# A change to a kernel

A Trainium2 kernel in raw Bass. Each change is traced through the code before it is run; then its result is given, and at the end why.

## The inputs

From the reference program:

~~~python
D_MODEL = 2048
BATCH = 1
SEQ = 256
DEPTH = 2
N_MIXERS = 2
HEAD_DIM = 128
MIX_WIDTH = D_MODEL
N_MEM_HEADS = 4
N_MIX_HEADS = (MIX_WIDTH - N_MEM_HEADS * HEAD_DIM) // HEAD_DIM
N_KV_GROUPS = 2
HEADS_PER_GROUP = N_MIX_HEADS // N_KV_GROUPS
N_MEM = 256
Q_BLOCK = 128
CMP_LEN = 32
CMP_STRIDE = 16
CMP_HIDDEN = 2 * HEAD_DIM
SEL_BLOCK = 64
N_SEL = 16
WINDOW = 512
N_BRANCH = 3
D_FF = 5632
CONV_WIDTH = 3
ROPE_THETA = 10000.0
NORM_EPS = 1e-6
SB_COLS = 3 * N_MIX_HEADS * HEAD_DIM + N_MEM_HEADS * HEAD_DIM
NSA_COLS = (N_MIX_HEADS * HEAD_DIM + 6 * N_KV_GROUPS * HEAD_DIM
            + N_BRANCH * N_MIX_HEADS + N_MEM_HEADS * HEAD_DIM)
kernel_name = "hybrid_stickbreak_nsa_memory_convffn"
_drawn_inputs = setup_inputs
def setup_inputs(seed: int = 0) -> dict:
    key = jax.random.key(seed)
    ks = jax.random.split(key, 16)
    f32 = jnp.float32
    n_sb = len(range(0, DEPTH, N_MIXERS))
    n_nsa = len(range(1, DEPTH, N_MIXERS))
    def normal(k, shape, scale):
        return jax.random.normal(k, shape, f32) * scale
    positions = (jax.random.randint(ks[2], (BATCH, 1), 0, 4096, dtype=jnp.int32)
                 + jnp.arange(SEQ, dtype=jnp.int32)[None, :])
    return {
        "x": normal(ks[0], (BATCH, SEQ, D_MODEL), 1.0),
        "mem": normal(ks[1], (BATCH, N_MEM, D_MODEL), 1.0),
        "positions": positions,
        "norm_g": 1.0 + normal(ks[3], (DEPTH, 5, D_MODEL), 0.05),
        "w_in_sb": normal(ks[4], (n_sb, D_MODEL, SB_COLS), D_MODEL ** -0.5),
        "w_in_nsa": normal(ks[5], (n_nsa, D_MODEL, NSA_COLS), D_MODEL ** -0.5),
        "cmp_pe": normal(ks[6], (n_nsa, 2, CMP_LEN, HEAD_DIM), 0.1),
        "cmp_w1": normal(ks[7], (n_nsa, 2, CMP_LEN * HEAD_DIM, CMP_HIDDEN), (CMP_LEN * HEAD_DIM) ** -0.5),
        "cmp_w2": normal(ks[8], (n_nsa, 2, CMP_HIDDEN, HEAD_DIM), CMP_HIDDEN ** -0.5),
        "w_mem_kv": normal(ks[9], (DEPTH, D_MODEL, 2 * N_MEM_HEADS * HEAD_DIM), D_MODEL ** -0.5),
        "w_o": normal(ks[10], (DEPTH, MIX_WIDTH, D_MODEL), MIX_WIDTH ** -0.5),
        "w_ffn_gate": normal(ks[11], (DEPTH, D_MODEL, D_FF), D_MODEL ** -0.5),
        "w_ffn_up": normal(ks[12], (DEPTH, D_MODEL, D_FF), D_MODEL ** -0.5),
        "ffn_conv_w": normal(ks[13], (DEPTH, CONV_WIDTH, D_FF), CONV_WIDTH ** -0.5),
        "ffn_conv_b": normal(ks[14], (DEPTH, D_FF), 0.01),
        "w_ffn_down": normal(ks[15], (DEPTH, D_FF, D_MODEL), D_FF ** -0.5),
    }
def setup_inputs(seed=0):
    import zlib
    import numpy as np
    out = dict(_drawn_inputs(seed))
    spreads = {}
    factors = {'ffn_conv_b': 7.036}
    for name, (base, spread) in spreads.items():
        noise = np.random.default_rng([zlib.crc32(name.encode()), seed]).standard_normal(out[name].shape)
        drawn = base * np.exp(spread * noise) if base else spread * noise
        out[name] = __import__('jax').numpy.asarray(drawn.astype(out[name].dtype))
    for name, factor in factors.items():
        out[name] = (out[name] * factor).astype(out[name].dtype)
    return out
~~~

## The kernel

This version passes the check below. Parts that the changes do not touch are left out, as marked.

~~~python
import itertools
from contextlib import ExitStack
import numpy as np
import concourse.bass as bass
from concourse import mybir
F32 = mybir.dt.float32
F32R = mybir.dt.float32r
BF16 = mybir.dt.bfloat16
I32 = mybir.dt.int32
ACT = mybir.ActivationFunctionType
ALU = mybir.AluOpType
AX_X = mybir.AxisListType.X
P = 128
T = 256
D = 2048
# ... lines 16 to 18 left out
W = 512
# ... lines 20 to 22 left out
NC = T // CMP_STRIDE - 1
# ... lines 24 to 27 left out
RING = 4
# ... lines 29 to 32 left out
C_IDENT, C_NEGL, C_NEGONES, C_FREQ = 0, P, 2 * P, 3 * P
C_SEL = 3 * P + P // 2
C_ONES, C_EPS, C_HALFPI = (C_SEL + 2 * NC + k for k in (0, 2, 3))
# ... lines 36 to 39 left out
class Chunk:
    def __init__(self, name, w, ci, x, banks, kts=range(0, DT, 2), kind="wide", gate=None):
        self.name, self.w, self.ci, self.x, self.banks = name, w, ci, x, banks
        self.kts, self.kind, self.gate = list(kts), kind, gate
        self.ticks = []
    @property
    def last(self):
# ... lines 47 to 49 left out
        self.pieces, self.chunks = [], {}
# ... lines 51 to 54 left out
        self.chunks[c.name] = c
# ... lines 56 to 62 left out
    def at(self, name, p=-1, off=0):
        return self.chunks[name].ticks[p] + off
    def do(self, tick, step, *args, on):
        for e in on.split():
            self.steps[e].setdefault(tick, []).append((step, args))
def schedule():
# ... lines 69 to 87 left out
    def ffn(l):
# ... lines 89 to 91 left out
        for c in range(4):
            s.run(s.chunk(f"d{l}{c}", f"down{l}", c, "mid", (0, 1) if c % 2 == 0 else (2, 3), kts=range(0, FT, 2),
                          gate=("mid", l) if c == 0 else None))
# ... lines 95 to 122 left out
    at, do = s.at, s.do
    def stage(name, turn, dest, banks=(6, 7), rope=0, scale="h"):
        k = len(s.staged)
        s.staged.append((name, banks, dest, rope, scale))
        do(at(name), "evac", k, on="act")
        if rope:
            for part in range(rope):
                do(at(name, off=part), "rope", k, part, on="dve")
        do(turn, "turn", k, on="pe")
        if dest != "ffn":
            do(turn, "turned", k, on="dve")
    def keep(name, dest, scale="h"):
        k = len(s.direct)
        s.direct.append((name, dest, scale))
# ... lines 137 to 143 stand in the diff
        if not feeds:
# ... lines 145 to 156 stand in the diff
            do(last + feeds[7] - 3 + c, "xsq", k + 1, c, on="act")
        do(last + feeds[7] + 1, "rx", k + 1, on="act dve")
        if k % 2 == 0:
            do(last + feeds[7] + 3, "rxturn", k + 1, on="pe dve")
    for j in range(8):
        do(2 * j - 3, "feed_mem", 0, j, on="act dve")
    for q in range(4):
        do(4 * q - 1, "mem_square", q, on="act dve")
    do(12, "msum", on="pe act dve")
    for q, t in enumerate((1, 2, 5, 9)):
# ... lines 167 to 172 left out
    stage("mem0k", at("qm0", 3), "km", scale="m")
# ... lines 174 to 258 left out
PLAN = schedule()
def build(nc, A):
    with ExitStack() as ctx:
        def sb(name, shape, dt=F32, stack=ctx):
            return stack.enter_context(nc.sbuf_tensor(name, shape, dt))
        def sem(name):
            return ctx.enter_context(nc.semaphore(name))
# ... lines 266 to 276 left out
        hi = [sb(f"hi{k}", [P, 2 * W], F32R) for k in range(RING)]
        lo = [sb(f"lo{k}", [P, 2 * W], F32R) for k in range(RING)]
# ... lines 279 to 285 left out
        mf = sb("mf", [P, 2, W])
# ... lines 287 to 289 left out
        ss, xs = sb("ss", [P, 2, 4]), sb("xs", [P, 2, 4])
        tot, xtot, root, rpost, rx, rxp, rmem, nrx = (sb(n, [P, 2]) for n in (
# ... lines 292 to 319 left out
        ang, red, tmp = region(shadow + [("v1_d", [P, 2, W], F32), ("cos_d", [P, 2, P], F32), ("sin_d", [P, 2, P], F32),
# ... lines 321 to 325 left out
        rows = [row0, row_h, row2, row_h]
        operand = {"h": h, "amem": amem, "o": o, "mid": mid}
        B = [ctx.enter_context(nc.psum_tensor(f"bank{b}", [P, W], F32)) for b in range(8)]
        landed = [sem(f"landed{k}") for k in range(RING)]
        hi_done, lo_done, piece_done = sem("hi_done"), sem("lo_done"), sem("piece_done")
        staged, roped = sem("staged"), sem("roped")
        turned, copied, kept = sem("turned"), sem("copied"), sem("kept")
        xturned, xhi_done, h_done = sem("xturned"), sem("xhi_done"), sem("h_done")
        mhi_done, mlo_done = sem("mhi_done"), sem("mlo_done")
        msq_act, msq_done, msum_done, mroot_done, rmem_done = (sem(n) for n in (
# ... lines 336 to 341 stand in the diff
        s_taps, s_shift, mturned = sem("s_taps"), sem("s_shift"), sem("mturned")
        rxp_ready, rxp_done = sem("rxp_ready"), sem("rxp_done")
        midhi_done, mid_done = sem("midhi_done"), sem("mid_done")
        ms_ready, mb_ready, me_ready, mp_ready, mt_ready, mpt_ready, mv_ready, mo_done = (sem(n) for n in (
            "ms_ready", "mb_ready", "me_ready", "mp_ready", "mt_ready", "mpt_ready", "mv_ready", "mo_done"))
        z_ready, abs_ready, ln_ready, sp_ready, c_ready, a_ready = (sem(n) for n in (
            "z_ready", "abs_ready", "ln_ready", "sp_ready", "c_ready", "a_ready"))
        neg_done = sem("neg_done")
        pv_ready, ho_done = sem("pv_ready"), sem("ho_done")
        ns_ready, nb0_ready, nb1_ready, ne0_ready, ne1_ready, np_ready, nt_ready, npt_act, npt_dve = (sem(n) for n in (
            "ns_ready", "nb0_ready", "nb1_ready", "ne0_ready", "ne1_ready", "np_ready", "nt_ready", "npt_act", "npt_dve"))
        gt_done, gtT_done, gexp_done, g_done = sem("gt_done"), sem("gtT_done"), sem("gexp_done"), sem("g_done")
        win_done, blkhi_done, blk_done = sem("win_done"), sem("blkhi_done"), sem("blk_done")
        hid_evac, hidT_done, hexp_done, hs_done = sem("hid_evac"), sem("hidT_done"), sem("hexp_done"), sem("hs_done")
        cmpm_done, cmp_done = sem("cmpm_done"), sem("cmp_done")
        ang_done, sin_done, cos_done, trig_done = sem("ang_done"), sem("sin_done"), sem("cos_done"), sem("trig_done")
        s_gains, s_small, s_x = sem("s_gains"), sem("s_small"), [sem(f"s_x{t}") for t in range(2)]
        s_mem = [sem(f"s_mem{q}") for q in range(4)]
        s_first, s_first_mem, warm_set = sem("s_first"), sem("s_first_mem"), sem("warm_set")
        first_whi, first_wlo, first_mhi, first_mlo = (sem(n) for n in ("first_whi", "first_wlo", "first_mhi", "first_mlo"))
        s_row, s_l1, s_out = sem("s_row"), sem("s_l1"), sem("s_out")
        act_step, dve_step, pool_step = sem("act_step"), sem("dve_step"), sem("pool_step")
        ident = cst[:, C_IDENT:C_IDENT + P]
        identb, stick_mask = msk[:, M_IDENT:M_IDENT + P], msk[:, M_STICK:M_STICK + P]
        causal_mask = msk[:, M_CAUSAL:M_CAUSAL + P]
        def col(c):
            return cst[:, c:c + 1]
# ... lines 369 to 375 stand in the diff
        COPIED = [k for k, v in enumerate(PLAN.staged) if v[2] != "ffn"]
        FFN = [k for k, v in enumerate(PLAN.staged) if v[2] == "ffn"]
        def kv_piece(c, p):
            return A[c.w][c.ci] if c.kind == "gates" else A[c.w][c.ci, c.kts[p] // (4 if c.kind == "cmp" else 2)]
        def size(c):
            return DT * 3 * HEADS if c.kind == "gates" else 2 * W
        def steps(engine, tick):
            return PLAN.steps[engine].get(tick, ())
        def half(t):
            return slice(t * P, (t + 1) * P)
        def scale_of(scale):
            return {"m": rmem, "h": rx, "p": rxp}[scale]
        def by_parity(f, a):
            return a.rearrange("p (m j) -> p j m", j=2) if f % 2 else a
        def ordered(f, a):
            return a.rearrange("p (j m) -> p j m", j=2) if f % 2 else a
        def feed_of(c):
            return 1 + (c.last >= PLAN.at("g0.0")) + (c.last >= PLAN.at("kcvc")) + (c.last >= PLAN.at("g1.0"))
        block = ctx.enter_context(nc.Block())
        @block.sync
        def _(sp_):
            def load(n):
                c, p = PLAN.pieces[n]
                k = n % RING
                if n == 0:
                    sp_.dma_start(raw[0][:, 0:W], kv_piece(c, p)[:, 0:W]).then_inc(s_first, 16)
                    sp_.dma_start(memT[:, 0:2, :], A["memT"][:, 0:2, :]).then_inc(s_first_mem, 16)
                    sp_.dma_start(raw[0][:, W:2 * W], kv_piece(c, p)[:, W:2 * W]).then_inc(landed[0], 16)
                    return
                if n >= RING:
                    sp_.wait_ge(lo_done, n - RING + 1)
                sp_.dma_start(raw[k][:, 0:size(c)], kv_piece(c, p)).then_inc(landed[k], 16)
            def load_mem(l, q):
                if l:
                    sp_.wait_ge(mf_done, 2 * PAIRS)
                    sp_.wait_ge(piece_done, PLAN.at(f"u0.{PAIRS - 1}") + 1)
# ... lines 412 to 415 left out
            def gain_row(k):
                if k in (1, 3):
                    sp_.wait_ge(piece_done, PLAN.at(f"u{k // 2}.{PAIRS - 1}") + 1)
                elif k == 2:
                    sp_.wait_ge(roped, PARTS[ROPED[-1]])
                sp_.dma_start(rows[k][:], A["post_gains"][k]).then_inc(s_row, 16)
            def small1():
                sp_.wait_ge(piece_done, PLAN.at("d03") + 1)
# ... lines 424 to 426 left out
            def taps_row(n, part):
# ... lines 428 to 430 left out
                else:
                    sp_.wait_ge(y_gain, 8 * (2 * l + 1))
# ... lines 433 to 445 left out
            for t in range(2):
                for c in range(4):
                    sp_.wait_ge(x_new, 8 * 3 + 4 * t + c + 1)
                    sp_.dma_start(A["out"][:, t, c * W:(c + 1) * W], x[:, t, c * W:(c + 1) * W]).then_inc(s_out, 16)
            sp_.wait_ge(s_out, 16 * 8)
        @block.tensor
        def _(pe_):
            mm, tr = nc.tensor.matmul, nc.tensor.transpose
            bank_read = {}
            def take(b, by, value):
                if b in bank_read:
                    pe_.wait_ge(*bank_read[b])
                bank_read[b] = (by, value)
            def add(out, lhsT, rhs, first=False, last=True):
                return mm(out, lhsT, rhs, start=first, stop=last, skip_group_check=True)
            where_staged = {v[0]: k for k, v in enumerate(PLAN.staged)}
            where_kept = {v[0]: k for k, v in enumerate(PLAN.direct)}
            def take_banks(c):
                for t, b in enumerate(c.banks):
                    if c.name in where_staged:
                        take(b, staged, 2 * where_staged[c.name] + t + 1)
                    elif c.name in where_kept:
# ... lines 468 to 474 stand in the diff
                kt0 = c.kts[p]
                if n == 0:
                    pe_.wait_ge(first_wlo, 1)
                    pe_.wait_ge(first_mlo, 1)
                elif c.gate and c.gate[0] == "m":
                    pe_.wait_ge(mlo_done, 8 * c.gate[1] + p + 1)
                elif c.gate and c.gate[0] == "h":
                    pe_.wait_ge(h_done, 8 * c.gate[1] + p + 1)
                elif c.gate and c.gate[0] == "mid":
                    pe_.wait_ge(mid_done, FT // 2 * c.gate[1] + p + 1)
                elif c.gate and kt0 < HEADS:
                    pe_.wait_ge(ho_done, HEADS * c.gate[1] + kt0 + 2)
                elif c.gate:
                    pe_.wait_ge(mo_done, MEM_HEADS * c.gate[1] + kt0 - HEADS + 2)
                k, u = n % RING, operand[c.x]
                for q in range(2):
                    w_hi, w_lo = (w[k][:, q * W:(q + 1) * W] for w in (hi, lo))
                    first, last = p == 0 and q == 0, p == len(c.kts) - 1 and q == 1
                    if (n, q) == (0, 1):
                        pe_.wait_ge(lo_done, 1)
                        pe_.wait_ge(mlo_done, 1)
                    for t in range(2):
                        out, kt = B[c.banks[t]][:, :], kt0 + q
                        add(out, u[:, kt, 0, half(t)], w_hi, first, False)
                        add(out, u[:, kt, 0, half(t)], w_lo, False, False)
                        m = add(out, u[:, kt, 1, half(t)], w_hi, False, last)
                m.then_inc(piece_done, 1)
            def apart(c, p, n):
                u = operand[c.x]
                def tile(t, n, p):
                    k = n % RING
                    for q in range(2):
                        w_hi, w_lo = (w[k][:, q * W:(q + 1) * W] for w in (hi, lo))
                        out, kt = B[c.banks[t]][:, :], c.kts[p] + q
                        add(out, u[:, kt, 0, half(t)], w_hi, False, False)
# ... lines 510 to 521 stand in the diff
                out = B[b][0:3 * HEADS, 0:T]
                for kt in range(DT):
                    at = slice(kt * 3 * HEADS, (kt + 1) * 3 * HEADS)
                    add(out, hi[k][:, at], h[:, kt, 0, :], kt == 0, False)
                    add(out, hi[k][:, at], h[:, kt, 1, :], False, False)
                    m = add(out, lo[k][:, at], h[:, kt, 0, :], False, kt == DT - 1)
                m.then_inc(piece_done, 1)
            def compress(c, p, n):
                b, k = c.banks[0], n % RING
                if p == 0:
                    take(b, hid_evac, c.ci + 1)
                    pe_.wait_ge(blk_done, c.ci + 1)
                out = B[b][0:4 * NC, 0:T]
                for q in range(4):
                    at = slice(q * T, (q + 1) * T)
                    add(out, blk[c.ci][:, 4 * p + q, :], hi[k][:, at], p == 0 and q == 0, False)
                    m = add(out, blk[c.ci][:, 4 * p + q, :], lo[k][:, at], False, p == 7 and q == 3)
                m.then_inc(piece_done, 1)
            def msum():
                take(4, mroot_done, 1)
# ... lines 542 to 546 left out
                                cst[:, C_ONES:C_ONES + 2], t == 0 and j == 0)
                m.then_inc(msum_done, 1)
            def turnx(f, j):
                if (f, j) == (0, 0):
                    pe_.wait_ge(s_small, SMALL)
                    pe_.wait_ge(s_x[0], 16)
                    pe_.wait_ge(s_x[1], 16)
                if f:
                    pe_.wait_ge(x_new, 8 * (f - 1) + (j + 1 if j < 2 else j // 2 * 2 + 2))
                b = 6 + j % 2
                take(b, h_done, 8 * f + j + 1)
                for q in range(2):
                    for t in range(2):
                        kt = 2 * j + q
                        m = tr(B[b][:, q * T + t * P:q * T + (t + 1) * P], x[:, t, kt * P:(kt + 1) * P], ident)
                m.then_inc(xturned, 1)
            def turn(k):
                name, banks, dest, rope, _ = PLAN.staged[k]
                if rope:
                    pe_.wait_ge(roped, PARTS[k])
                else:
                    pe_.wait_ge(staged, 2 * k + 2)
                for i, b in enumerate(banks):
                    take(b, copied, 2 * COPIED.index(k) + i + 1)
                    for q in range(2):
                        for t in range(2):
                            at = (2 * i + q) * P
                            m = tr(B[b][:, q * T + t * P:q * T + (t + 1) * P], st[:, k % 2, t, at:at + P], ident)
                    m.then_inc(turned, 1)
            def turnmid(n):
                pe_.wait_ge(mf_done, 2 * n + 2)
                for b in range(2):
                    take(4 + b, mid_done, 2 * n + b + 1)
# ... lines 580 to 593 left out
            def memA(g):
# ... lines 595 to 600 left out
            def memB(g):
# ... lines 602 to 607 left out
            def memC(g):
# ... lines 609 to 615 left out
            def stickA(hd):
# ... lines 617 to 685 left out
            def nsaB(hd):
                pe_.wait_ge(np_ready, hd + 1)
                for b, by in ((0, npt_act), (1, npt_dve)):
                    X = B[6 + b]
# ... lines 690 to 693 left out
                    tr(X[0:NC, 3 * P:4 * P], psc[:, b, 0:NC], ident).then_inc(nt_ready, 1)
            def nsaC(hd):
# ... lines 696 to 703 left out
                for b, pt in enumerate((pts, ptw)):
                    at = slice((2 * b + g) * P, (2 * b + g + 1) * P)
                    add(O[:, 0:T], v1[:, 0, at], pt[:, 0:T], b == 0, False)
                    add(O[:, P:T], v1[:, 1, at], pt[:, T:T + P], False, False)
                for b, pt in enumerate((pts, ptw)):
                    m = add(O[:, half(b)], vcmp[0:NC, g, :], pt[0:NC, 3 * P:4 * P], False, b == 1)
                m.then_inc(pv_ready, 1)
            kinds = {"wide": wide, "gates": gates, "cmp": compress}
            does = {"msum": msum, "turnx": turnx, "turn": turn, "turnmid": turnmid, "rxturn": rxturn, "memA": memA, "memB": memB, "memC": memC,
                    "stickA": stickA, "stickB": stickB, "stickC": stickC, "gatesT": gatesT, "hidT": hidT, "cmp": cmp,
                    "nsaA": nsaA, "nsaB": nsaB, "nsaC": nsaC}
            for n, (c, p) in enumerate(PLAN.pieces):
                if n:
# ... lines 717 to 722 stand in the diff
                    does[step](*args)
        @block.scalar
        def _(act_):
            act = nc.scalar.activation
            done = [0]
            def finish(ins):
# ... lines 729 to 733 left out
            act(guard[:, 7:8], guard[:, 6:7], ACT.Copy)
            def first_pieces():
                act_.wait_ge(s_first, 16)
                act(hi[0][:, 0:W], raw[0][:, 0:W], ACT.Copy).then_inc(first_whi, 1)
                act_.wait_ge(s_gains, 16)
                act_.wait_ge(s_first_mem, 16)
                act(amem[:, 0, 0, :], memT[:, 0, :], ACT.Copy, scale=gains[:, 0, 2, 0:1]).then_inc(first_mhi, 1)
                act_.wait_ge(landed[0], 16)
                act(hi[0][:, W:2 * W], raw[0][:, W:2 * W], ACT.Copy).then_inc(hi_done, 1)
                act(amem[:, 1, 0, :], memT[:, 1, :], ACT.Copy, scale=gains[:, 0, 2, 1:2]).then_inc(mhi_done, 1)
            def round_piece(n):
# ... lines 745 to 748 left out
                act_.wait_ge(landed[k], 16 * (n // RING + 1))
                if n >= RING:
                    act_.wait_ge(piece_done, n - RING + 1)
                act(hi[k][:, 0:w], raw[k][:, 0:w], ACT.Copy).then_inc(hi_done, 1)
            def feed_mem(l, j):
# ... lines 754 to 757 left out
                if l:
                    act_.wait_ge(piece_done, PLAN.at("d03", 7) + 1)
                for q in range(2):
                    kt = 2 * j + q
                    m = act(amem[:, kt, 0, :], quarters[l][j // 2][:, kt % 4, :], ACT.Copy,
                            scale=gains[:, l, 2, kt:kt + 1])
                m.then_inc(mhi_done, 1)
            def mem_square(q):
# ... lines 766 to 768 left out
                act(msq[:, min(q, 1), :], quarters[0][q].rearrange("p k t -> p (k t)"), ACT.Square).then_inc(msq_act, 1)
            def msum():
                act_.wait_ge(s_small, SMALL)
                act(neg[:], cst[:, C_NEGL:C_NEGL + 2 * P], ACT.Copy).then_inc(neg_done, 1)
                act_.wait_ge(msum_done, 1)
                act(root[:], B[4][:, 0:4].rearrange("p (t o) -> p t o", o=2)[:, :, 0], ACT.Sqrt, bias=col(C_EPS),
                    scale=1.0 / D).then_inc(mroot_done, 1)
            def turnx(f, j):
                l, g = FEED_GAIN[f]
                if f == 2:
                    act_.wait_ge(mlo_done, 16)
                act_.wait_ge(xturned, 8 * f + j + 1)
                for q in range(2):
# ... lines 782 to 787 stand in the diff
                    for t in range(2):
                        act_.wait_ge(s_x[t], 16)
                else:
                    act_.wait_ge(x_new, 8 * (f - 1) + 2 * c + 2)
                for t in range(2):
                    if c:
                        act_.wait_ge(x_sq, 8 * f + 2 * (c - 1) + t + 1)
                    act(mf[:, t, :], x[:, t, c * W:(c + 1) * W], ACT.Square, accum_out=xs[:, t, c:c + 1])\
                        .then_inc(x_sq, 1)
            def rx_root(f):
                act_.wait_ge(xtot_done, f + 1)
                act(root[:], xtot[:], ACT.Sqrt, bias=col(C_EPS), scale=1.0 / D).then_inc(root_x, 1)
            def evac(k):
                name, _, _, _, scale = PLAN.staged[k]
                c = PLAN.chunks[name]
                if scale == "m":
# ... lines 804 to 810 left out
                act_.wait_ge(piece_done, c.last + 1)
# ... lines 812 to 814 left out
            def keep(k):
                name, dest, scale = PLAN.direct[k]
# ... lines 817 to 820 left out
                if scale == "m":
# ... lines 822 to 824 left out
                act_.wait_ge(piece_done, c.last + 1)
                for t in range(2):
                    act(to[:, t, :], B[c.banks[t]][:, :], ACT.Copy, scale=scale_of(scale)[:, t:t + 1])\
                        .then_inc(kept, 1)
            def ychunk(k, i):
                c = PLAN.chunks["od"[k % 2] + f"{k // 2}{i}"]
                n = 4 * k + i
                if i:
                    act_.wait_ge(y_sq, 2 * n)
                act_.wait_ge(piece_done, c.last + 1)
# ... lines 835 to 860 stand in the diff
            def memA(g):
                act_.wait_ge(mb_ready, g + 1)
                for t in range(2):
                    act(pm[:, t, :], B[4][:, t * T:(t + 1) * T], ACT.Exp, bias=nb[:, t:t + 1], scale=SCALE,
                        accum_out=sums[:, t:t + 1]).then_inc(me_ready, 1)
            def memB(g):
                act_.wait_ge(mt_ready, g + 1)
                act(ptm[:].rearrange("p a t -> p (a t)"), B[6][:, :], ACT.Copy).then_inc(mpt_ready, 1)
            def stickA(hd):
                act_.wait_ge(z_ready, hd + 1)
                act(ab[:], B[4][:, 0:384], ACT.Abs, scale=SCALE).then_inc(abs_ready, 1)
                act_.wait_ge(abs_ready, hd + 1)
                finish(act(ab[:], ab[:], ACT.Exp, scale=-1.0))
                act(ab[:], ab[:], ACT.Ln, bias=1.0).then_inc(ln_ready, 1)
            def stickB(hd):
                act_.wait_ge(c_ready, hd + 1)
                act(aw[:], B[4][:, 0:384], ACT.Exp, scale=SCALE).then_inc(a_ready, 1)
# ... lines 878 to 881 left out
            def midhi(n):
                l, i = divmod(n, PAIRS)
                for b in range(2):
                    act_.wait_ge(mturned, 2 * n + b + 1)
                    kt = 4 * i + 2 * b
                    act(mid[:, kt:kt + 2, 0, :], B[4 + b][:, :].rearrange("p (q t) -> p q t", q=2), ACT.Copy)\
                        .then_inc(midhi_done, 1)
            def angles():
# ... lines 890 to 892 left out
                for k in range(2):
                    act(cosf[:, :, k * P // 2:(k + 1) * P // 2], tmp[:].rearrange("p (t f) -> p t f", t=2), ACT.Sin,
                        scale=-1.0, bias=col(C_HALFPI)).then_inc(cos_done, 1)
            def gates():
                act_.wait_ge(piece_done, PLAN.at("gates") + 1)
                act(gt[0:3 * HEADS, :], B[4][0:3 * HEADS, 0:T], ACT.Copy).then_inc(gt_done, 1)
# ... lines 899 to 904 left out
            def windows(k):
                act_.wait_ge(win_done, k + 1)
                act(blk[k][:, :, 0:2 * NC], blkf[k][:], ACT.Copy).then_inc(blkhi_done, 1)
            def hidden(k):
                act_.wait_ge(piece_done, PLAN.at(f"cmp{k}") + 1)
                act(hidp[0:4 * NC, :], B[5 - k][0:4 * NC, 0:T], ACT.Copy).then_inc(hid_evac, 1)
            def hidT(k):
                act_.wait_ge(hidT_done, k + 1)
                act(ehid[:, 0, :], B[5 - k][:, 0:4 * NC], ACT.Exp, scale=-1.0).then_inc(hexp_done, 1)
            def nsaA(hd):
# ... lines 915 to 918 left out
                for k, (dst, src) in enumerate(first):
                    m = act(dst, src, ACT.Exp, bias=nb[:, k:k + 1], scale=SCALE, accum_out=sums[:, k:k + 1])
                m.then_inc(ne0_ready, 1)
                act_.wait_ge(nb1_ready, hd + 1)
                for b in range(2):
                    m = act(ps1[:, b, :], S1[:, b * T:(b + 1) * T], ACT.Exp, bias=nb[:, 4 + b:5 + b], scale=SCALE,
                            accum_out=sums[:, 4 + b:5 + b])
                m.then_inc(ne1_ready, 1)
            def nsaB(hd):
# ... lines 928 to 934 stand in the diff
            for n in range(-LEAD, TICKS):
                if n + LEAD < TICKS:
                    round_piece(n + LEAD)
                if n == 1:
                    for t in range(2):
                        act_.dma_start(x[:, t, :], A["x"][:, t, :]).then_inc(s_x[t], 16)
# ... lines 941 to 943 left out
        def _(dve):
            tt, ts, stt = nc.vector.tensor_tensor, nc.vector.tensor_scalar, nc.vector.scalar_tensor_tensor
# ... lines 946 to 955 left out
            def first_pieces():
                dve.wait_ge(first_whi, 1)
                tt(lo[0][:, 0:W], raw[0][:, 0:W], hi[0][:, 0:W].bitcast(F32), ALU.subtract).then_inc(first_wlo, 1)
# ... lines 959 to 962 left out
                tt(lo[0][:, W:2 * W], raw[0][:, W:2 * W], hi[0][:, W:2 * W].bitcast(F32), ALU.subtract).then_inc(lo_done, 1)
                dve.wait_ge(mhi_done, 1)
                memory_rest(1).then_inc(mlo_done, 1)
            def split_piece(n):
# ... lines 967 to 971 left out
                tt(lo[k][:, 0:w], raw[k][:, 0:w], hi[k][:, 0:w].bitcast(F32), ALU.subtract).then_inc(lo_done, 1)
            def feed_mem(l, j):
# ... lines 974 to 976 left out
                for q in range(2):
                    kt = 2 * j + q
                    m = stt(amem[:, kt, 1, :], quarters[l][j // 2][:, kt % 4, :], gains[:, l, 2, kt:kt + 1],
                            amem[:, kt, 0, :].bitcast(F32), ALU.mult, ALU.subtract)
                m.then_inc(mlo_done, 1)
            def mem_square(q):
                if q:
                    dve.wait_ge(msq_act, q + 1)
                    tt(msq[:, 0, :], msq[:, 0, :], msq[:, 1, :], ALU.add).then_inc(msq_done, 1)
            def msum():
                dve.wait_ge(mroot_done, 1)
# ... lines 988 to 998 stand in the diff
                nc.vector.reduce_sum(xtot[:], xs[:], AX_X).then_inc(xtot_done, 1)
                dve.wait_ge(root_x, f + 1)
                nc.vector.reciprocal(rx[:], root[:]).then_inc(rx_done, 1)
                if f == 2:
                    dve.wait_ge(rx_done, f + 1)
                    ts(nrx[:], rx[:], -1.0, None, ALU.mult).then_inc(g_done, 1)
            def turned_copy(k):
                name, banks, dest, rope, _ = PLAN.staged[k]
                for i, b in enumerate(banks):
                    dve.wait_ge(turned, 2 * COPIED.index(k) + i + 1)
                    two = slice(2 * i, 2 * i + 2)
# ... lines 1010 to 1013 left out
            def rope(k, part):
# ... lines 1015 to 1024 left out
                tt(a, u, c, ALU.mult)
                tt(b[:, :, 0:m], u[:, :, m:P], s_[:, :, 0:m], ALU.mult)
                finish(tt(b[:, :, m:P], u[:, :, 0:m], s_[:, :, m:P], ALU.mult))
                tt(u, a, b, ALU.add).then_inc(roped, 1)
            def ychunk(k, i):
                c = PLAN.chunks["od"[k % 2] + f"{k // 2}{i}"]
                n = 4 * k + i
                if i == 0:
                    dve.wait_ge(s_row, 16 * (k + 1))
                row = rows[k][:, i * W:(i + 1) * W]
                dve.wait_ge(piece_done, c.last + 1)
                tt(y[:, i, 1, :], B[c.banks[1]][:, :], row, ALU.mult).then_inc(y_gain, 1)
                dve.wait_ge(y_sq, 2 * n + 1)
                tt(y[:, i, 0, :], B[c.banks[0]][:, :], row, ALU.mult).then_inc(y_gain, 1)
# ... lines 1039 to 1064 stand in the diff
                            m = stt(x[:, t, part], y[:, 0, t, part], rpost[:, t:t + 1], x[:, t, part], ALU.mult, ALU.add)
                        m.then_inc(x_new, 1)
                    return
                for t in range(2):
                    dve.wait_ge(y_scaled, 6 * k + 2 * (c - 1) + t + 1)
                    at = x[:, t, c * W:(c + 1) * W]
                    tt(at, at, y[:, c, t, :], ALU.add).then_inc(x_new, 1)
            def memA(g):
                dve.wait_ge(ms_ready, g + 1)
                finish(nc.vector.reduce_max(mxs[:, 0:2], B[4][:].rearrange("p (t m) -> p t m", t=2), AX_X))
                ts(nb[:, 0:2], mxs[:, 0:2], -SCALE, None, ALU.mult).then_inc(mb_ready, 1)
                dve.wait_ge(me_ready, 2 * g + 2)
                finish(nc.vector.reciprocal(rs[:, 0:2], sums[:, 0:2]))
                for t in range(2):
                    m = ts(pm[:, t, :], pm[:, t, :], rs[:, t:t + 1], None, ALU.mult)
                m.then_inc(mp_ready, 1)
            def split_out(k, src, by):
                finish(ts(o[:, k, 0, :], src, 1.0, None, ALU.mult))
                tt(o[:, k, 1, :], src, o[:, k, 0, :].bitcast(F32), ALU.subtract).then_inc(by, 1)
            def memC(g):
                dve.wait_ge(mv_ready, g + 1)
                split_out(HEADS + g % MEM_HEADS, B[5][:, 0:T], mo_done)
            def stickA(hd):
# ... lines 1088 to 1092 left out
                tt(spl[:], rl[:], sph[:].bitcast(F32), ALU.subtract).then_inc(sp_ready, 1)
# ... lines 1094 to 1096 left out
            def conv(n, part):
# ... lines 1098 to 1103 left out
                if part == 0:
                    dve.wait_ge(staged, 2 * k + 2)
                    dve.wait_ge(s_taps, 32 * (n + 1))
                    tt(cv[:], g, row[2], ALU.mult).then_inc(conv_step, 1)
                elif part == 1:
                    after(1)
                    tt(cv[:], cv[:], row[3], ALU.add).then_inc(conv_step, 1)
                elif part == 2:
                    tt(mf[:, 1, :], g[:, 0, :], taps[:, 1, :], ALU.mult).then_inc(conv_step, 1)
                    after(3)
                    tt(cv[:, 1, :], cv[:, 1, :], mf[:, 1, :], ALU.add).then_inc(conv_step, 1)
                elif part == 3:
                    dve.wait_ge(s_shift, 48 * (n + 1))
                    tt(mf[:, 0, :], later[:, 1, :], taps[:, 1, :], ALU.mult).then_inc(conv_step, 1)
                    after(5)
                    tt(cv[:, 0, :], cv[:, 0, :], mf[:, 0, :], ALU.add).then_inc(conv_step, 1)
                elif part == 4:
                    tt(later, later, row[0], ALU.mult).then_inc(conv_step, 1)
                else:
                    after(7)
                    tt(cv[:], cv[:], later, ALU.add).then_inc(conv_done, 1)
            def gateup(n):
                k = FFN[2 * n + 1]
                for t in range(2):
                    dve.wait_ge(silu_done, 2 * n + t + 1)
                    dve.wait_ge(staged, 2 * k + t + 1)
                    tt(mf[:, t, :], st[:, k % 2, t, :], cv[:, t, :], ALU.mult).then_inc(mf_done, 1)
            def midlo(n):
                l, i = divmod(n, PAIRS)
                for b in range(2):
                    dve.wait_ge(midhi_done, 2 * n + b + 1)
                    kt = 4 * i + 2 * b
                    tt(mid[:, kt:kt + 2, 1, :], B[4 + b][:, :].rearrange("p (q t) -> p q t", q=2),
                       mid[:, kt:kt + 2, 0, :].bitcast(F32), ALU.subtract).then_inc(mid_done, 1)
# ... lines 1138 to 1176 left out
            def nsaA(hd):
# ... lines 1178 to 1181 left out
                ts(nb[:, 0:4], mxs[:, 0:4], GUARD, -SCALE, ALU.max, ALU.mult).then_inc(nb0_ready, 1)
                dve.wait_ge(ns_ready, 2 * hd + 2)
                finish(rm(mxs[:, 4:6], S1[:, :].rearrange("p (b t) -> p b t", b=2), AX_X))
                ts(nb[:, 4:6], mxs[:, 4:6], GUARD, -SCALE, ALU.max, ALU.mult).then_inc(nb1_ready, 1)
            def nsaS(hd):
# ... lines 1187 to 1189 left out
                finish(nc.vector.reciprocal(rs[:, 0:6], guard[:, 0:6]))
                finish(tt(wgt[:, 0:6], rs[:, 0:6], G[:, hd, :], ALU.mult))
                parts = [psc[:, 0, 0:NC], psc[:, 1, 0:NC], ps0[:, 0, :], ps0[:, 1, :], ps1[:, 0, :], ps1[:, 1, :]]
                for k, part in enumerate(parts):
                    m = ts(part, part, wgt[:, k:k + 1], None, ALU.mult)
                m.then_inc(np_ready, 1)
            def nsaB(hd):
                dve.wait_ge(nt_ready, 2 * hd + 2)
                copy(ptw[:], B[7][:, :]).then_inc(npt_dve, 1)
            def nsaC(hd):
# ... lines 1200 to 1206 stand in the diff
                if n + LEAD < TICKS:
                    split_piece(n + LEAD)
                for step, args in steps("dve", n):
                    does[step](*args)
        @block.gpsimd
        def _(pool):
            tt, ts = nc.gpsimd.tensor_tensor, nc.gpsimd.tensor_scalar
# ... lines 1214 to 1220 left out
            def angles():
# ... lines 1222 to 1234 left out
                ts(sinf[:, :, 0:m], sinf[:, :, m:P], -1.0, None, ALU.mult).then_inc(trig_done, 1)
# ... lines 1236 to 1311 left out
~~~

## The check

Each version is built for the chip and then run in the instruction-level simulator with its race detector on. The run must end, and the outputs must be finite and agree with the reference within bounds. A version can fail by a data race, a semaphore race, a deadlock, NaN or inf, wrong values, a read of memory that it has not written, or a refusal by the build. The simulator fills memory that was never written with NaN and refuses most reads of bytes that still belong to an earlier tile.

## Change 1, to the kernel above

~~~diff
--- before.py
+++ after.py
@@ -137,7 +137,7 @@
         do(at(name), "keep", k, on="act")
     def post(k, names, feeds):
         last = at(names[3])
-        for c, n in enumerate(names if feeds else names[:3]):
+        for c, n in enumerate(names if k == 1 else names[:3]):
             do(at(n), "ychunk", k, c, on="act dve")
         do(at(names[3], 1), "warm", k, on="act")
         do(at(names[0], 5), "gain_row", k, on="sp")
@@ -145,12 +145,17 @@
             for t in range(2):
                 do(last, "last_tile", t, on="act dve")
             return
-        do(last, "post", k, on="act dve")
+        if k == 1:
+            do(last, "post", k, on="act dve")
+        else:
+            do(last - 3, "tile", k, 0, on="act dve")
+            do(last, "tile", k, 1, on="act dve")
         late = [0, 0, 1, 2]
         for c in range(4):
             if c:
                 do(last + late[c], "xscale", k, c, on="act")
-            do(last + late[c], "xadd", k, c, on="dve")
+            if c or k == 1:
+                do(last + late[c], "xadd", k, c, on="dve")
             for j in (2 * c, 2 * c + 1):
                 do(last + feeds[j], "turnx", k + 1, j, on="pe act dve")
         for c in range(4):
@@ -336,6 +341,7 @@
             "msq_act", "msq_done", "msum_done", "mroot_done", "rmem_done"))
         y_sq, y_gain, root_y, rpost_done = sem("y_sq"), sem("y_gain"), sem("root_y"), sem("rpost_done")
         tile0_done = sem("tile0_done")
+        xhi_first, h_first = sem("xhi_first"), sem("h_first")
         tot_done, y_scaled, x_new = sem("tot_done"), sem("y_scaled"), sem("x_new")
         x_sq, xtot_done, root_x, rx_done = sem("x_sq"), sem("xtot_done"), sem("root_x"), sem("rx_done")
         conv_step, conv_done, silu_done, mf_done = sem("conv_step"), sem("conv_done"), sem("silu_done"), sem("mf_done")
@@ -369,7 +375,8 @@
         SMALL = 16 * 2
         L1_LOADS = 16 * 3
         TICKS = len(PLAN.pieces)
-        APART = PLAN.chunks["d13"].ticks[-RING:]
+        APART = {t: name for name in ("o03", "o13", "d13") for t in PLAN.chunks[name].ticks[-RING:]}
+        NORMS = [0, 2, 3, 5, 7]
         FEED_GAIN = [(0, 0), (0, 2), (1, 0), (1, 2)]
         ROPED = [k for k, v in enumerate(PLAN.staged) if v[3]]
         PARTS = {k: sum(v[3] for v in PLAN.staged[:k + 1]) for k in ROPED}
@@ -468,7 +475,7 @@
                         take(b, kept, 2 * where_kept[c.name] + t + 1)
                     else:
                         n = 4 * (2 * int(c.name[1]) + (c.name[0] == "d")) + int(c.name[2])
-                        take(b, y_sq if t else y_gain, 2 * n + 2)
+                        take(b, y_sq if t and c.name not in ("o03", "o13") else y_gain, 2 * n + 2)
             def wide(c, p, n):
                 if p == 0:
                     take_banks(c)
@@ -510,12 +517,25 @@
                         add(out, u[:, kt, 0, half(t)], w_lo, False, False)
                         m = add(out, u[:, kt, 1, half(t)], w_hi, False, p == len(c.kts) - 1 and q == 1)
                     return m
-                if n == APART[0]:
-                    for i, n0 in enumerate(APART):
-                        pe_.wait_ge(lo_done, n0 + 1)
-                        m = tile(0, n0, p + i)
+                if n == c.ticks[-RING]:
+                    for i in range(RING):
+                        pe_.wait_ge(lo_done, n + i + 1)
+                        m = tile(0, n + i, p + i)
                     m.then_inc(tile0_done, 1)
                 tile(1, n, p).then_inc(piece_done, 1)
+            def first_feed(c, n):
+                take_banks(c)
+                f, k = c.gate[1], n % RING
+                for q in range(2):
+                    w_hi, w_lo = (w[k][:, q * W:(q + 1) * W] for w in (hi, lo))
+                    pe_.wait_ge(*((xhi_done, 8 * f + 1) if q else (xhi_first, f // 2 + 1)))
+                    for t in range(2):
+                        add(B[c.banks[t]][:, :], h[:, q, 0, half(t)], w_hi, q == 0, False)
+                        add(B[c.banks[t]][:, :], h[:, q, 0, half(t)], w_lo, False, False)
+                    pe_.wait_ge(*((h_done, 8 * f + 1) if q else (h_first, f // 2 + 1)))
+                    for t in range(2):
+                        m = add(B[c.banks[t]][:, :], h[:, q, 1, half(t)], w_hi, False, False)
+                m.then_inc(piece_done, 1)
             def gates(c, p, n):
                 b, k = c.banks[0], n % RING
                 take(b, gt_done, 1)
@@ -717,6 +737,8 @@
                     pe_.wait_ge(lo_done, n + 1)
                 if n in APART:
                     apart(c, p, n)
+                elif c.gate in (("h", 1), ("h", 3)) and p == 0:
+                    first_feed(c, n)
                 else:
                     kinds[c.kind](c, p, n)
                 for step, args in steps("pe", n):
@@ -782,6 +804,8 @@
                     kt = 2 * j + q
                     m = act(ordered(f, h[:, kt, 0, :]), by_parity(f, B[6 + j % 2][:, q * T:(q + 1) * T]), ACT.Copy,
                             scale=gains[:, l, g // 2, kt:kt + 1])
+                    if f % 2 and kt == 0:
+                        m.then_inc(xhi_first, 1)
                 m.then_inc(xhi_done, 1)
             def xsq(f, c):
                 if f == 0:
@@ -835,26 +859,32 @@
                 act(mf[:, 0, :], B[c.banks[0]][:, :], ACT.Square, accum_out=ss[:, 0, i:i + 1]).then_inc(y_sq, 1)
                 act_.wait_ge(y_gain, 2 * n + 1)
                 act(mf[:, 1, :], B[c.banks[1]][:, :], ACT.Square, accum_out=ss[:, 1, i:i + 1]).then_inc(y_sq, 1)
+            def last_square(k, t):
+                c = PLAN.chunks[("o03", None, "o13", "d13")[k]]
+                n = NORMS[k] + t + 1
+                act_.wait_ge(y_sq, 8 * k + 6)
+                if t:
+                    act_.wait_ge(piece_done, c.last + 1)
+                else:
+                    act_.wait_ge(tile0_done, (1, None, 2, 3)[k])
+                act(mf[:, t, :], B[c.banks[t]][:, :], ACT.Square, accum_out=ss[:, t, 3:4]).then_inc(y_sq, 1)
+                act_.wait_ge(tot_done, n)
+                act(root[:, t:t + 1], tot[:, t:t + 1], ACT.Sqrt, bias=col(C_EPS), scale=1.0 / D).then_inc(root_y, 1)
+            def tile(k, t):
+                last_square(k, t)
             def last_tile(t):
-                act_.wait_ge(y_sq, 30)
-                if t:
-                    act_.wait_ge(piece_done, TICKS)
-                else:
-                    act_.wait_ge(tile0_done, 1)
-                act(mf[:, t, :], B[PLAN.chunks["d13"].banks[t]][:, :], ACT.Square, accum_out=ss[:, t, 3:4]).then_inc(y_sq, 1)
-                act_.wait_ge(tot_done, 4 + t)
-                act(root[:, t:t + 1], tot[:, t:t + 1], ACT.Sqrt, bias=col(C_EPS), scale=1.0 / D).then_inc(root_y, 1)
-                act_.wait_ge(rpost_done, 4 + t)
+                last_square(3, t)
+                act_.wait_ge(rpost_done, NORMS[3] + t + 1)
                 for c in (1, 2, 3):
                     act_.wait_ge(y_gain, 31 + t if c == 3 else 30)
                     act(y[:, c, t, :], y[:, c, t, :], ACT.Copy, scale=rpost[:, t:t + 1]).then_inc(y_scaled, 1)
             def warm(k):
                 act(guard[:, 7:8], col(C_EPS), ACT.Sqrt)
             def post(k):
-                act_.wait_ge(tot_done, k + 1)
+                act_.wait_ge(tot_done, NORMS[k + 1])
                 act(root[:], tot[:], ACT.Sqrt, bias=col(C_EPS), scale=1.0 / D).then_inc(root_y, 1)
             def xscale(k, c):
-                act_.wait_ge(rpost_done, k + 1)
+                act_.wait_ge(rpost_done, NORMS[k + 1])
                 act_.wait_ge(y_gain, 8 * k + 2 * c + 2)
                 for t in range(2):
                     act(y[:, c, t, :], y[:, c, t, :], ACT.Copy, scale=rpost[:, t:t + 1]).then_inc(y_scaled, 1)
@@ -928,7 +958,7 @@
                 act_.wait_ge(nt_ready, 2 * hd + 1)
                 act(pts[:], B[6][:, :], ACT.Copy).then_inc(npt_act, 1)
             does = {"feed_mem": feed_mem, "msum": msum, "turnx": turnx, "mem_square": mem_square, "xsq": xsq, "xscale": xscale, "rx": rx_root, "evac": evac,
-                    "keep": keep, "ychunk": ychunk, "warm": warm, "last_tile": last_tile, "post": post, "memA": memA, "memB": memB,
+                    "keep": keep, "ychunk": ychunk, "warm": warm, "tile": tile, "last_tile": last_tile, "post": post, "memA": memA, "memB": memB,
                     "stickA": stickA, "stickB": stickB, "silu": silu, "midhi": midhi, "angles": angles,
                     "gates": gates, "gatesT": gatesT, "windows": windows, "hidden": hidden, "hidT": hidT,
                     "nsaA": nsaA, "nsaB": nsaB}
@@ -988,11 +1018,16 @@
                 nc.vector.reciprocal(rmem[:], root[:]).then_inc(rmem_done, 1)
             def turnx(f, j):
                 l, g = FEED_GAIN[f]
-                dve.wait_ge(xhi_done, 8 * f + j + 1)
                 for q in range(2):
                     kt = 2 * j + q
+                    if f % 2 and kt == 0:
+                        dve.wait_ge(xhi_first, f // 2 + 1)
+                    else:
+                        dve.wait_ge(xhi_done, 8 * f + j + 1)
                     m = stt(ordered(f, h[:, kt, 1, :]), by_parity(f, B[6 + j % 2][:, q * T:(q + 1) * T]),
                             gains[:, l, g // 2, kt:kt + 1], ordered(f, h[:, kt, 0, :].bitcast(F32)), ALU.mult, ALU.subtract)
+                    if f % 2 and kt == 0:
+                        m.then_inc(h_first, 1)
                 m.then_inc(h_done, 1)
             def rx_inverse(f):
                 dve.wait_ge(x_sq, 8 * (f + 1))
@@ -1039,26 +1074,41 @@
             def post(k):
                 dve.wait_ge(y_sq, 8 * (k + 1))
                 nc.vector.reduce_sum(tot[:], ss[:], AX_X).then_inc(tot_done, 1)
-                dve.wait_ge(root_y, k + 1)
+                dve.wait_ge(root_y, NORMS[k + 1])
                 nc.vector.reciprocal(rpost[:], root[:]).then_inc(rpost_done, 1)
+            def last_norm(k, t):
+                n = NORMS[k] + t + 1
+                dve.wait_ge(y_sq, 8 * k + 7 + t)
+                nc.vector.reduce_sum(tot[:, t:t + 1], ss[:, t, :], AX_X).then_inc(tot_done, 1)
+                dve.wait_ge(root_y, n)
+                nc.vector.reciprocal(rpost[:, t:t + 1], root[:, t:t + 1]).then_inc(rpost_done, 1)
+                dve.wait_ge(rpost_done, n)
+            def last_gain(k, t):
+                c = PLAN.chunks[("o03", None, "o13", "d13")[k]]
+                tt(y[:, 3, t, :], B[c.banks[t]][:, :], rows[k][:, 3 * W:4 * W], ALU.mult).then_inc(y_gain, 1)
+            def first_add(k, t, j):
+                part = slice(j * T, (j + 1) * T)
+                return stt(x[:, t, part], y[:, 0, t, part], rpost[:, t:t + 1], x[:, t, part], ALU.mult, ALU.add)
+            def tile(k, t):
+                last_norm(k, t)
+                for j in range(2):
+                    m = first_add(k, t, j)
+                    if t:
+                        m.then_inc(x_new, 1)
+                last_gain(k, t)
             def last_tile(t):
-                dve.wait_ge(y_sq, 31 + t)
-                nc.vector.reduce_sum(tot[:, t:t + 1], ss[:, t, :], AX_X).then_inc(tot_done, 1)
-                tt(y[:, 3, t, :], B[PLAN.chunks["d13"].banks[t]][:, :], rows[3][:, 3 * W:4 * W], ALU.mult).then_inc(y_gain, 1)
-                dve.wait_ge(root_y, 4 + t)
-                nc.vector.reciprocal(rpost[:, t:t + 1], root[:, t:t + 1]).then_inc(rpost_done, 1)
-                dve.wait_ge(rpost_done, 4 + t)
+                last_norm(3, t)
                 for j in range(2):
-                    part = slice(j * T, (j + 1) * T)
-                    m = stt(x[:, t, part], y[:, 0, t, part], rpost[:, t:t + 1], x[:, t, part], ALU.mult, ALU.add)
+                    m = first_add(3, t, j)
                 m.then_inc(x_new, 1)
+                last_gain(3, t)
                 for c in (1, 2, 3):
                     dve.wait_ge(y_scaled, 18 + 3 * t + c)
                     at = x[:, t, c * W:(c + 1) * W]
                     tt(at, at, y[:, c, t, :], ALU.add).then_inc(x_new, 1)
             def xadd(k, c):
                 if c == 0:
-                    dve.wait_ge(rpost_done, k + 1)
+                    dve.wait_ge(rpost_done, NORMS[k + 1])
                     for j in range(2):
                         part = slice(j * T, (j + 1) * T)
                         for t in range(2):
@@ -1200,7 +1250,7 @@
                 dve.wait_ge(pv_ready, HEADS + hd + 1)
                 split_out(hd, B[4][:, 0:T], ho_done)
             does = {"feed_mem": feed_mem, "msum": msum, "turnx": turnx, "rx": rx_inverse, "turned": turned_copy,
-                    "rope": rope, "ychunk": ychunk, "post": post, "xadd": xadd, "last_tile": last_tile, "mem_square": mem_square, "memA": memA, "memC": memC, "stickA": stickA,
+                    "rope": rope, "ychunk": ychunk, "post": post, "xadd": xadd, "tile": tile, "last_tile": last_tile, "mem_square": mem_square, "memA": memA, "memC": memC, "stickA": stickA,
                     "stickC": stickC, "conv": conv, "rxturn": rxturn, "gateup": gateup, "midlo": midlo, "gatesT": gatesT,
                     "windows": windows, "hidT": hidT, "cmp": cmp, "nsaA": nsaA, "nsaS": nsaS, "nsaB": nsaB, "nsaC": nsaC}
             for n in range(-LEAD, TICKS):
~~~

### Trace

1. Hunks in order.
- `schedule.post`: for k 0 and 2 only three `ychunk` steps; `tile` 0 at `last - 3`, `tile` 1 at `last`; `xadd` c=0 only for k=1.
- New semaphores `xhi_first`, `h_first`.
- `APART` becomes a dict over the last four ticks of o03, o13, d13; `NORMS = [0, 2, 3, 5, 7]`.
- `take_banks`: bank 1 of o03/o13 waits on `y_gain`.
- PE `apart` is generalised; `first_feed` handles piece 0 of gates ("h",1) and ("h",3).
- ACT `turnx`: the kt=0 activation increments `xhi_first`.
- ACT `last_square`, `tile`, `last_tile`; renumbered waits in `post`, `xscale`.
- DVE `turnx`: kt=0 waits `xhi_first` and increments `h_first`.
- DVE `last_norm`, `last_gain`, `first_add`, `tile`, `last_tile`, `post`, `xadd`.
- The two `does` tables.

2. Schedule: can `tile` 0 at `last - 3` deadlock? Let n0 be the first apart tick. PE waits `lo_done` up to n0+4 before `tile0_done`. ACT must have rounded piece n0+3 before it blocks in `tile(k,0)` at tick n0. `round_piece(n + LEAD)` precedes the steps of tick n, so LEAD must be at least 3. The LEAD line is left out, but `do(2 * j - 3, "feed_mem", 0, j...)` places a step at tick -3 and the loop starts at -LEAD, which points to 3. With 3, rounding n0+3 waits `piece_done` n0, posted after piece n0-1. DVE's split has the same order. No cycle then appears.

3. Ring slots during apart: pieces n0..n0+3 occupy four different slots of RING 4. Tile 0 reads all four, and tile 1 reads one per tick and then increments `piece_done`. Slot n0%4 is rewritten only after `piece_done` n0+1, when both uses are complete, since matmuls complete in program order. With eight pieces, apart starts at p=4, so start=False is right, and p=7, q=1 carries the stop. Whether the o chunks' ticks are contiguous is in left-out lines; `last - 3` and `n + i` rely on it.

4. `tile0_done`: one increment each for o03, o13, d13. The table `(1, None, 2, 3)[k]` gives 1, 2, 3 for k=0, 2, 3.

5. Norm counts. `tot_done` rises by 2, 1, 2, 2 for k=0..3, with prefixes 0, 2, 3, 5, 7. `post(1)` waits 3; `xscale(0)` waits 2; `xscale(2)` waits 5; `last_square(3,1)` waits 7. `root_y` and `rpost_done` rise alike. These agree.

6. `y_sq` and `y_gain`: for k=0, three chunks give 6, then the tiles give 7 and 8. DVE waits `8*k + 7 + t`, so 7 and 8. `xscale(0,3)` waits `y_gain` 8, met by `last_gain(0,1)`. In d13, c=3 waits 31+t, and increments 31 and 32 come from `last_gain`, issued by DVE before it waits `y_scaled`. No cycle.

7. Banks of o03 at release: `take` stores (`y_gain`, 8). The last reader of each bank is DVE `last_gain`, which follows that tile's ACT square through `y_sq`, so count 8 covers all four reads. During tile 0, PE writes `banks[1]` while ACT and then DVE read `banks[0]`: separate banks. For tile 1, ACT waits `c.last + 1`, and DVE reads bank 1 only after `y_sq` 8. By then DVE has issued `last_gain(k,0)` on the other bank.

8. `x_new`: for k=0, tile 0 adds nothing, tile 1 gives 1 and 2, and `xadd` c=1..3 brings it to 8. `turnx(1,0)` waits 1. DVE is strict FIFO, so the t=0 adds precede the t=1, j=0 increment. `xsq(1,0)` waits 2. Both feed halves are there. The adds read `rpost` after `dve.wait_ge(rpost_done, n)`, which is the wait the Vector engine's stale-scalar warning asks for.

9. Small buffers. `root[:,1]`, written by ACT, against DVE's read of `root[:,0]`: disjoint. `ss[:,1,3]` against the reduction of `ss[:,0,:]`: disjoint. `mf[:,1]` is rewritten after `y_sq` 8k+6. `xsq(k+1,0)` rewrites `mf` after `x_new`, which is downstream of `y_sq` 8k+8. `tot` is replaced only after ACT's `root_y`. All ordered.

10. `first_feed`: are its products right? For q=0: hi·hi with start=True per bank, hi·lo, then lo·hi after `h_first`; for q=1 the same after `xhi_done` 8f+1 and `h_done` 8f+1. The two t values use different banks, so one start does not clear the other's bits. `f // 2 + 1` gives 1 for f=1 and 2 for f=3. `lo_done` was waited for before dispatch. The values are complete.

11. Now the producer side of that early signal. For f=1, j=0, both copies are in one bank, `B[6 + j % 2]` = B[6]: q=0 is columns 0:256 and q=1 is columns 256:512. ACT runs `act(... B[6][:, 0:256] ...)` with `m.then_inc(xhi_first, 1)`, then immediately `act(... B[6][:, 256:512] ...)` with `xhi_done`. DVE formerly waited `xhi_done` 8f+j+1 = 9 before any read of B[6]. It now waits only `dve.wait_ge(xhi_first, f // 2 + 1)`, value 1, then issues `stt` reading B[6][:, 0:256].

12. Does anything order ACT's q=1 read against DVE's q=0 read? ACT has no wait between its two activations. DVE's `xhi_done` wait comes at q=1, after its first stt. Neither PE's `xhi_first` wait nor `h_first` holds ACT. So the two reads are unordered and start at nearly the same moment, both over 128 partitions of bank 6. The Trainium skill's PSUM page says two different engines on one bank and quadrant collide even with disjoint columns and even when both only read; it reports ScalarE read with VectorE read raising the error and returning wrong data. The columns are disjoint, but the bank is the unit.

13. Might the kernel elsewhere rely on shared reads? `ychunk` has ACT on bank 0 and DVE on bank 1, then swaps them behind `y_sq` 2n+1 and `y_gain` 2n+1; `midlo` waits `midhi_done` per bank. The printed code keeps the engines apart by bank. For f=3 the same overlap recurs with `xhi_first` 2; f=0 and f=2 keep the old wait.

14. Weighing: the tile split, its counters and `first_feed`'s arithmetic hold on the printed lines, given LEAD of 3 and contiguous o ticks. The early `xhi_first` leaves ACT's read of B[6] columns 256:512 unordered with DVE's read of columns 0:256, on every schedule, first at feed 1. The forecast is a PSUM bank conflict there, reported as a race. The remaining doubt is whether the detector counts two reads.

Verdict before the run: it fails with a data race (chance of passing: 22 in 100).

### Result

The version failed with a data race.

~~~text
PsumBankConflict: PSUM bank conflict (core 0): DVE READ(bank6) and the earlier Activation READ(bank6) both use PSUM bank 6, partitions 0-31, and nothing orders them: the earlier instruction is Activation instruction #280 and engine DVE is only synchronized with Activation instructions through #279.
Prior Instruction I-14267 : ACT Activation out=[dt.float32r@h_set+512:[[8192, 128], [1, 256]]] in=[dt.float32@bank6_set+256:[[512, 128], [1, 2], [2, 128]], 0, dt.float32@gains_set+17:[[96, 128], [1, 1]], 0] func=ActivationFunctionType.Copy  update:S[xhi_done]++1
Current Instruction I-17652 : DVE TensorScalarPtr wait:S[xhi_first]>=1 out=[dt.float32r@h_set+256:[[8192, 128], [1, 256]]] in=[dt.float32@bank6_set:[[512, 128], [1, 2], [2, 128]], dt.float32@gains_set+16:[[96, 128], [1, 1]], dt.float32@h_set:[[8192, 128], [1, 256]]] op0=AluOpType.mult reverse0=False op1=AluOpType.subtract reverse1=False apply_transpose=False is_tensor_scalar_addr=False is_scalar_tensor_tensor=True is_tensor_tensor_scan=False negate_second_output=False  update:S[h_first]++1
~~~

## Trying a fix

Step 12 found this fault: DVE's I-17652, released by `xhi_first` 1, reads bank 6 while ACT's I-14267, the q=1 copy incrementing `xhi_done`, remains unordered. DVE must wait for `xhi_done` before either read; PE's early `xhi_first` and `h_first` starts can stay. Feed 3 shares the line.

~~~diff
--- before.py
+++ after.py
@@ -1019,10 +1019,7 @@
             def turnx(f, j):
                 l, g = FEED_GAIN[f]
+                dve.wait_ge(xhi_done, 8 * f + j + 1)
                 for q in range(2):
                     kt = 2 * j + q
-                    if f % 2 and kt == 0:
-                        dve.wait_ge(xhi_first, f // 2 + 1)
-                    else:
-                        dve.wait_ge(xhi_done, 8 * f + j + 1)
                     m = stt(ordered(f, h[:, kt, 1, :]), by_parity(f, B[6 + j % 2][:, q * T:(q + 1) * T]),
                             gains[:, l, g // 2, kt:kt + 1], ordered(f, h[:, kt, 0, :].bitcast(F32)), ALU.mult, ALU.subtract)
~~~

`xhi_done` 8f+j+1 is posted by ACT's second copy, so both ACT reads of the bank precede both DVE reads for feeds 1 and 3. No count changes, and ACT waits for nothing new, so no deadlock is added. PE still begins on `xhi_first`. The remaining risk is a later fault, in the o13 tiles or the d13 tail, that this conflict hid; the printed counts there agree. Chance of passing: 85 in 100.

The patched version passed the check.

The run confirms that the change passes with `xhi_done` waited for before both DVE reads; the patched version was not run on a chip. The patch cures the fault and gives up the overlap of DVE's q=0 `stt` with ACT's q=1 copy; PE still starts on `xhi_first`. "DVE must wait for `xhi_done` before either read" is too strong: only the q=1 read must, and a wait on `h_first` before ACT's q=1 copy in feeds 1 and 3 would order the reads too.

## Why change 1 failed

The rule that decides the case is in the Trainium skill's PSUM page: two engines on one bank and quadrant at once collide, even with disjoint columns and even when both only read. Before the change, one DVE wait ahead of the loop over q held both reads until ACT had finished with the bank. On a chip, overlapping reads would raise `PSUM_COLLISION` and mostly return wrong data; this kernel was not run on one.

The trace in hindsight. Steps 11 and 12 decided it, and both hold.

The recount agrees: `xhi_done` 9 for f=1, j=0; `NORMS` prefixes 0, 2, 3, 5, 7; `y_gain` 8 for o03.

Step 2 inferred a LEAD of 3 from the tick -3 steps, and step 3 assumed contiguous o ticks; both rest on left-out lines. The doubt in step 14 is settled: the checker does count two reads. The patched version keeps the tile split, `first_feed` and the counters, so the check accepts them together. The failing run reported feed 1 and not the recurrence for f=3 that step 13 names; the patched wait covers both feeds.

To carry over. When a change signals a consumer on another engine after the first of several instructions that access one PSUM bank, check whether the producer engine's remaining accesses share a bank and quadrant with the consumer's and are left unordered with them; disjoint columns and read-only access do not separate the engines.
